# A change to a kernel

A Trainium2 kernel in raw Bass. Each change is traced through the code before it is run; then its result is given, and at the end why.

## The inputs

From the reference program:

~~~python
D_MODEL = 1024
BATCH = 1
SEQ = 1024
DEPTH = 1
DEC_BATCH = 8
DEC_SEQ = 8
PAST_LEN = 8192
PAGE_SIZE = 128
HEAD_DIM = 64
N_HEADS_A = D_MODEL // 128
WIDTH_A = N_HEADS_A * HEAD_DIM
WIDTH_B = D_MODEL - WIDTH_A
MIX_WIDTH = WIDTH_A + WIDTH_B
DILATED_BRANCHES = ((128, 1), (512, 4), (2048, 16))
WIN_MAX = 2048
CONV_WIDTH = 31
D_FF = 2816
N_MEM = 256
N_HEADS_X = 4
HEAD_DIM_X = D_MODEL // N_HEADS_X
EPS = 1e-6
kernel_name = 'hybrid_dilated_conformer_decoder_step'
_drawn_inputs = setup_inputs
def setup_inputs(seed: int = 0) -> dict:
    key = jax.random.key(seed)
    ks = iter(jax.random.split(key, 48))
    nrm = lambda shape, scale: jax.random.normal(next(ks), shape, jnp.float32) * scale
    gain = lambda shape: 1.0 + nrm(shape, 0.02)
    w_buf = min(WIN_MAX, PAST_LEN)
    L = DEPTH
    return {
        'x_prompt': nrm((BATCH, SEQ, D_MODEL), 1.0),
        'x_sample': nrm((DEC_BATCH, DEC_SEQ, D_MODEL), 1.0),
        'mem_prompt': nrm((BATCH, N_MEM, D_MODEL), 1.0),
        'cache_win_k': nrm((L, DEC_BATCH, w_buf, N_HEADS_A, HEAD_DIM), 1.0),
        'cache_win_v': nrm((L, DEC_BATCH, w_buf, N_HEADS_A, HEAD_DIM), 1.0),
        'cache_conv': nrm((L, DEC_BATCH, CONV_WIDTH - 1, WIDTH_B), 0.5),
        'cache_mem_k': nrm((L, DEC_BATCH, N_MEM, N_HEADS_X, HEAD_DIM_X), 1.0),
        'cache_mem_v': nrm((L, DEC_BATCH, N_MEM, N_HEADS_X, HEAD_DIM_X), 1.0),
        'ffn1_norm': gain((L, D_MODEL)),
        'ffn1_gate': nrm((L, D_MODEL, D_FF), D_MODEL ** -0.5),
        'ffn1_up': nrm((L, D_MODEL, D_FF), D_MODEL ** -0.5),
        'ffn1_down': nrm((L, D_FF, D_MODEL), D_FF ** -0.5),
        'mix_norm': gain((L, D_MODEL)),
        'w_in': nrm((L, D_MODEL, 3 * WIDTH_A + 2 * WIDTH_B), D_MODEL ** -0.5),
        'conv_w': nrm((L, CONV_WIDTH, WIDTH_B), CONV_WIDTH ** -0.5),
        'conv_b': nrm((L, WIDTH_B), 0.02),
        'conv_ln_g': gain((L, WIDTH_B)),
        'conv_ln_b': nrm((L, WIDTH_B), 0.02),
        'w_out': nrm((L, MIX_WIDTH, D_MODEL), MIX_WIDTH ** -0.5),
        'xattn_norm': gain((L, D_MODEL)),
        'mem_norm': gain((L, D_MODEL)),
        'w_cq': nrm((L, D_MODEL, N_HEADS_X * HEAD_DIM_X), D_MODEL ** -0.5),
        'w_ck': nrm((L, D_MODEL, N_HEADS_X * HEAD_DIM_X), D_MODEL ** -0.5),
        'w_cv': nrm((L, D_MODEL, N_HEADS_X * HEAD_DIM_X), D_MODEL ** -0.5),
        'w_co': nrm((L, N_HEADS_X * HEAD_DIM_X, D_MODEL), (N_HEADS_X * HEAD_DIM_X) ** -0.5),
        'ffn2_norm': gain((L, D_MODEL)),
        'ffn2_gate': nrm((L, D_MODEL, D_FF), D_MODEL ** -0.5),
        'ffn2_up': nrm((L, D_MODEL, D_FF), D_MODEL ** -0.5),
        'ffn2_down': nrm((L, D_FF, D_MODEL), D_FF ** -0.5),
        'final_norm': gain((D_MODEL,)),
    }
def setup_inputs(seed=0):
    import zlib
    import numpy as np
    out = dict(_drawn_inputs(seed))
    spreads = {}
    factors = {'ffn1_norm': 6.81,
     'mix_norm': 2.694,
     'conv_b': 3.682,
     'conv_ln_g': 50.52,
     'conv_ln_b': 59.304,
     'xattn_norm': 23.089,
     'mem_norm': 8.644,
     'ffn2_norm': 26.368,
     'final_norm': 25.104,
     'cache_win_k': 2.756,
     'cache_win_v': 3.339}
    for name, (base, spread) in spreads.items():
        noise = np.random.default_rng([zlib.crc32(name.encode()), seed]).standard_normal(out[name].shape)
        drawn = base * np.exp(spread * noise) if base else spread * noise
        out[name] = __import__('jax').numpy.asarray(drawn.astype(out[name].dtype))
    for name, factor in factors.items():
        out[name] = (out[name] * factor).astype(out[name].dtype)
    return out
~~~

## The kernel

This version passes the check below. Parts that the changes do not touch are left out, as marked.

~~~python
from collections import defaultdict
from contextlib import ExitStack
import concourse.bass as bass
import numpy as np
from concourse import mybir
F32 = mybir.dt.float32
F32R = mybir.dt.float32r
ALU = mybir.AluOpType
ACT = mybir.ActivationFunctionType
AX = mybir.AxisListType
P = 128
D = 1024
KT = D // P
SEQ, NB, TS = 1024, 8, 8
TSAMP = NB * TS
# ... lines 16 to 25 left out
NMEM, HX, HDX = 256, 4, 256
# ... lines 27 to 33 left out
QT = SEQ // P
# ... lines 35 to 77 left out
def decoder_layer(nc, I, O):
# ... lines 79 to 85 left out
    mix = nc.dram_tensor("mix_scratch", (KT * P, T), F32).ap()
# ... lines 87 to 105 left out
    with ExitStack() as g:
        alloc(g, "gap", [P, GAP])
        with ExitStack() as f:
            xtok = alloc(f, "xtok", [P, QT, D])
            squared = alloc(f, "squared", [P, 8, D])
        with ExitStack() as f:
            ytok = alloc(f, "ytok", [P, QT + 1, D])
# ... lines 113 to 123 left out
        with ExitStack() as f:
            gain = alloc(f, "gain", [P, D])
# ... lines 126 to 130 left out
        with ExitStack() as f:
            mh = alloc(f, "mh", [P, KT, NMEM], F32R)
            ml = alloc(f, "ml", [P, KT, NMEM], F32R)
            mem_gain = alloc(f, "mem_gain", [P, D])
# ... lines 135 to 138 left out
            xlast = alloc(f, "xlast", [TSAMP, D])
            vvT = alloc(f, "vvT", [P, KT, NMEM])
            kvT = alloc(f, "kvT", [P, KT, NMEM])
            kvtok = alloc(f, "kvtok", [P, 2, D])
# ... lines 143 to 209 left out
    with ExitStack() as g:
# ... lines 211 to 217 left out
        cqc = alloc(g, "cqc", [P, 4, KT, HX * TS])
        cq = alloc(g, "cq", [P, KT, TSAMP])
        below = alloc(g, "below", [P, GAP + 2 * KT * T - 6 * SEQ - 4 * KT * NMEM - 6 * NMEM - 20 - KT * (4 * HX * TS + TSAMP)])
        cV = alloc(g, "cV", [P, 4, 2, D])
        mix_end = alloc(g, "mix_end", [P, NC * KT * 384 - 8 * D])
        cK = alloc(g, "cK", [P, 2, 2, D])
        cV13 = alloc(g, "cV13", [P, 2, D])
        Xb = Xs[:, 0:3 * NMEM].rearrange("p (a n) -> p a n", n=NMEM)
        XT = Xs[:, 3 * NMEM:5 * NMEM].rearrange("p (a k c) -> p a k c", a=2, k=2)
        cO = Xs[:, 0:D]
        cPT = XT[:, 1]
    with ExitStack() as g:
        cV1 = [alloc(g, "cV12", [P, 2, D]), alloc(g, "cV10", [P, 2, D]), alloc(g, "cV11", [P, 2, D])]
# ... lines 231 to 233 left out
    ps = ctx.enter_context(nc.psum_tensor("ps", [P, 8, 512], F32))
# ... lines 235 to 242 left out
    W = {n: I[n].rearrange("o (k p) n -> p (o k) n", p=P) for n in
         ("ffn1_gate", "ffn1_up", "ffn2_gate", "ffn2_up", "w_in", "w_out", "w_cq", "w_ck", "w_cv", "w_co")}
    DOWN = {n: I[n].rearrange("o f n -> (o f) n") for n in ("ffn1_down", "ffn2_down")}
# ... lines 246 to 264 left out
    class Sems:
        def __init__(self, tag, shared=None, base=None):
            self.tag, self.made, self.base = tag, {} if shared is None else shared, defaultdict(int, base or {})
# ... lines 268 to 271 left out
    S = {n: Sems(n) for n in ("st", "mk", "conv", "pa", "sa", "xa", "xs")}
# ... lines 273 to 281 left out
    of_ffn = {f"in{q}": 16 * (2 + 1 + 3 * REST) for q in range(4)} | {
        "whi": NP + NS * REST, "lo": NP + NS * REST, "mix": 8 * REST, "gate": 12, "pp": 28 * REST, "up": 12 * REST,
# ... lines 284 to 294 left out
        S[n] = Sems("g", shared, base)
# ... lines 296 to 299 left out
    x_tok = I["x_prompt"].rearrange("b t d -> (b t) d")
    xs_tok = I["x_sample"].rearrange("b t d -> (b t) d")
    mem_tok = I["mem_prompt"].rearrange("b t d -> (b t) d")
    rows = [("ffn1_norm", G_FFN1, 8), ("mix_norm", G_MIX, 8), ("xattn_norm", G_X, 8), ("mem_norm", G_MEM, 8),
            ("ffn2_norm", G_FFN2, 8), ("final_norm", G_FIN, 8), ("conv_b", V_CB, 4), ("conv_ln_g", V_LG, 4),
            ("conv_ln_b", V_LB, 4)]
    cache_conv = I["cache_conv"].rearrange("o (a b) t c -> (b t) (o a) c", b=4)
    new_conv_s = OUT["new_conv_sample"].rearrange("o (a b) t c -> (b t) (o a) c", b=4)
    new_conv_p = OUT["new_conv_prompt"].rearrange("o b t c -> (o b t) c")
    win_p = {n: OUT[f"new_win_{n}_prompt"].rearrange("o b (t p) h e -> p (o b t) (h e)", p=P) for n in "kv"}
    win_s = {n: OUT[f"new_win_{n}_sample"].rearrange("o b t h e -> (o b t) (h e)") for n in "kv"}
    mem_o = {n: OUT[f"new_mem_{n}_prompt"].rearrange("o b (t p) h e -> p (o b t) (h e)", p=P) for n in "kv"}
    win_c = {n: I[f"cache_win_{n}"].rearrange("o b w h e -> (o b) w (h e)") for n in "kv"}
    mem_c = {n: I[f"cache_mem_{n}"].rearrange("o b (p j) h e -> (o b) p j (h e)", j=2) for n in "kv"}
    wsteps = [(p, t) for p in range(2) for t in range(QT)]
    WN, WP = len(wsteps), len(wsteps) // 2
    xsteps = [(p, t) for p in range(2) for t in range(QT)]
# ... lines 317 to 322 stand in the diff
    SJ = SQ * (KG + 2)
    KD = (OB // 2 + 1) * 16
    VD = (OB // 2 + 2) * 16
    def key_job(q, g):
        return q * KG + 2 * max(q - 1, 0) + g
    def prob_job(q):
        return key_job(q + 1, KG) if q + 1 < SQ else SJ - 2
    def turns(n):
        p, t = wsteps[n]
        own = [("p", h, 0) for h in range(2)]
        early = {0: [("k", 0, 0), ("k", 0, 1)], 1: [("f", 0, 0), ("f", 0, 1)], WP - 1: [("v", 1, 0), ("v", 1, 1)],
# ... lines 334 to 376 left out
    def mix_halves():
        seq = [("tile", 0)]
        for k in range(1, KT):
            seq += [("tile", k), ("lo", k - 1)]
        return seq + [("lo", KT - 1)]
# ... lines 382 to 394 left out
    def _(sp):
        def load_unit(parity, split_needed, src, dst=None):
            sp.wait_ge(w_split, split_needed)
            sp.dma_start(raw[:, parity] if dst is None else dst, src).then_inc(raw_full[parity], 16)
        def ffn_loads(name, s):
# ... lines 400 to 407 left out
            lo, mix_ = s.base["lo"], s.base["mix"]
# ... lines 409 to 411 left out
            for q in range(4):
                sp.wait_ge(s["lo"], lo + q + 1)
                load_pair(1, q, 0)
            for q in (0, 1, 2, 3):
                sp.wait_ge(s["lo"], lo + 4 + q + 1)
                load_down(q, 0)
            def rest(i):
                row = i * (2 * P) + 2 * P
                for n, q in enumerate((0, 2, 1, 3)):
                    sp.wait_ge(s["lo"], i * NS + (lo + NP - ND + n + 1))
                    load_pair(0, q, row)
                for w in range(2):
                    for q, need in ((2, 5), (3, 6), (0, 0), (1, 7)):
                        if need:
                            sp.wait_ge(s["lo"], i * NS + (lo + NP + 7 * w + need))
# ... lines 427 to 455 left out
                sp.dma_start(mixin[:, c, q * kn:(q + 1) * kn, 0:n], src[q * kn * P:(q + 1) * kn * P, c0:c0 + n]
                             .rearrange("(k p) t -> p k t", p=P)).then_inc(s[name], 16)
        L = S["load"]
        def load_tile(m):
            n, t = tile_rows(m), m - MT
            src = mem_tok[m * P:m * P + n, :] if m < MT else x_tok[t * P:t * P + n, :] if t < QT else xs_tok
            sp.dma_start(tokens_of(m), src).then_inc(L[f"in{group_of(m)}"], 16)
        def load_kv(u):
            if u >= 4:
                sp.wait_ge(w_split, u - 1)
            sp.dma_start(raw[:, u % 4] if u % 4 < 2 else raw_far[:, u % 4 - 2],
# ... lines 467 to 474 stand in the diff
        load_tile(MT + 2)
        load_kv(2)
        load_tile(MT + 3)
        load_kv(3)
        for t in range(4, QT + 1):
            load_tile(MT + t)
            if t in (5, 7):
                load_kv(4 + (t == 7))
        for name, c0, n in rows:
            v = I[name]
            v = v.rearrange("(k p) -> k p", p=P) if name == "final_norm" else v.rearrange("o (k p) -> (o k) p", p=P)
            sp.dma_start(small[c0:c0 + n, :], v).then_inc(L["small"], 16)
        sp.dma_start(taps_in[:], I["conv_w"].rearrange("o t c -> (o t) c")).then_inc(L["small"], 16)
# ... lines 488 to 493 left out
        sp.wait_ge(N1["lo"], N1.base["lo"] + NP + NS * REST)
# ... lines 495 to 500 left out
        def load_bias(i, p):
            sp.dma_start(pb[:, p], I["prompt_bias"][4 * i + 2 * p:4 * i + 2 * p + 2, :, :].rearrange("h p n -> p h n")
# ... lines 503 to 515 left out
        for i in range(1, H // 4):
            for p in range(2):
                sp.wait_ge(A["s_full"], i * WN + WP * (p + 1))
# ... lines 519 to 524 left out
        sp.dma_start(sbias[:], I["sample_bias"]).then_inc(B["bias"], 16)
# ... lines 526 to 545 left out
        with sp.Fori(0, NB // 2 - 1) as i:
            for q in range(2):
                sp.wait_ge(B["s_full"], i * 2 + (q + 2))
                load_keys(i * 2 + (q + 1), (q + 1) % 2)
                load_values(i * 2 + q, q, i * (2 * TS) + q * TS)
        sp.wait_ge(B["s_full"], NB)
# ... lines 552 to 554 left out
        M = S["so"]
# ... lines 556 to 584 left out
        Y = S["xs"]
# ... lines 586 to 594 left out
        sp.dma_start(cq[:], zx[:, SEQ:T].rearrange("(k p) t -> p k t", p=P)).then_inc(Y["q_in"], 16)
# ... lines 596 to 610 left out
        sp.wait_ge(X["o_full"], XN + QT * HX)
# ... lines 612 to 617 left out
        for p in range(2):
            sp.wait_ge(X[f"ost{p}"], 16 * (HX // 2) + 16)
        for n in (4, 5):
            load_sample_values(n)
        M = S["sc"]
# ... lines 623 to 629 left out
        sp.dma_start(gain[:], I["final_norm"].unsqueeze(0).to_broadcast([P, D])
# ... lines 631 to 640 left out
    def _(pool):
# ... lines 642 to 648 left out
        def split(src, filled, full, m, hi, lo, slot_sem, slot_need, hi_here=True):
# ... lines 650 to 655 left out
            pool.tensor_tensor(lo, src, hi.bitcast(F32), ALU.subtract).then_inc(w_split, 1)
        def ffn_split(name, s):
            lo, mix_, pp, dn = s.base["lo"], s.base["mix"], s.base["pp"] + 28, s.base["down"]
            def cut(q, r, n):
                pool.tensor_copy(ring_hi(r), quadrant(q)).then_inc(s["whi"], 1)
                pool.wait_ge(s["whi"], n)
                pool.tensor_tensor(ring_lo(r), quadrant(q), ring_hi(r).bitcast(F32), ALU.subtract).then_inc(s["lo"], 1)
            for n in range(NP):
# ... lines 664 to 669 left out
                cut(q, n % RING, lo + n + 1)
            def rest(i):
# ... lines 672 to 682 left out
                def cut_next(q, n):
                    slot_free(n)
                    cut(q, n % RING, i * NS + (lo + NP + n + 1))
# ... lines 686 to 737 left out
        def sum_samples(k):
            C = S["conv"]
# ... lines 740 to 763 left out
        def memory_split():
            L = S["load"]
# ... lines 766 to 769 left out
        def sort_classes():
            A = S["pa"]
            for i in range(H // 4):
                for p in range(2):
# ... lines 774 to 778 left out
                    for src, dst in ((kTp, kc), (vT, vc)):
                        if p == 0 and dst is kc:
# ... lines 781 to 797 left out
    def _(pe):
        pe.sem_inc(unit_done, SLOTS)
        pe.sem_inc(S["f1"]["pp"], 28)
        pe.sem_inc(S["pa"]["s_full"], WN)
        pe.sem_inc(S["sa"]["s_full"], 2)
# ... lines 803 to 807 left out
        def ffn(s, sn, beside_last=None, beside_first=None, out=None):
            lo, sg, hid, res = s.base["lo"], s.base["sg"], s.base["hid"], s.base["res"]
            def product(out, r, k0, k1, a_hi, a_lo, first, last, more=False):
                for k in range(k0, k1):
                    mm = three(out, ring_hi(r)[:, k - k0], ring_lo(r)[:, k - k0], a_hi(k), a_lo(k), first and k == k0,
                               last and k == k1 - 1, more)
                return mm
            def plain(w, c, f):
                c0, n = CHUNKS[c]
                j = 6 * w + 2 * c + f
                if c == 0:
                    pe.wait_ge(s["lo"], lo + 4 * w + 2 * f + 2)
                if j < 4:
                    if out is not None:
# ... lines 822 to 833 left out
            def down(it, lo_need, hid_need, bank, by_rows, beside=None):
                for j in range(NC * KT):
# ... lines 836 to 840 left out
                    if d % 4 == 0 and c == 0:
                        pe.wait_ge(s["lo"], lo_need(d // 4))
# ... lines 843 to 845 left out
                    if beside is not None and j == 2:
# ... lines 847 to 852 left out
                    if beside is not None:
                        beside(c, d)
            def halved(i, beside=None):
                pp, cp, ad = s.base["pp"] + 28, s.base["up"], s.base["part"]
                for w in range(2):
                    one, two, three_ = ((0, 2, 4), (6, 4, 2))[w]
                    for m in range(7):
                        n = 7 * w + m
                        pe.wait_ge(s["lo"], i * NS + (lo + NP + n + 1))
# ... lines 862 to 865 left out
                        for c in range(2):
# ... lines 867 to 878 left out
                            if m == 0:
                                mm = product(ps[:, one + c, 0:CW], n % RING, 0, 4, lambda k: hh[:, k, x0:x1],
                                             lambda k: hl[:, k, x0:x1], True, True)
                            elif m == 1:
                                mm = product(ps[:, three_ + c, 0:CW], n % RING, 0, 4, lambda k: th[:, 0, k, x0:x1],
                                             lambda k: tl[:, 0, k, x0:x1], True, True)
                            elif m == 2:
                                mm = product(ps[:, one + c, 0:CW], n % RING, 0, 4, lambda k: th[:, 1, k, x0:x1],
                                             lambda k: tl[:, 1, k, x0:x1], False, True, True)
                            elif m == 3:
                                mm = product(ps[:, two + c, 0:CW], n % RING, 4, 8, lambda k: hh[:, k, x0:x1],
                                             lambda k: hl[:, k, x0:x1], True, True)
                            elif m == 4:
                                mm = product(ps[:, one + c, 0:CW], n % RING, 0, 4, lambda k: hh[:, k, y0:y1],
                                             lambda k: hl[:, k, y0:y1], False, True, True)
                            elif m == 5:
                                mm = product(ps[:, three_ + c, 0:CW], n % RING, 0, 4, lambda k: th[:, 2, k, x0:x1],
                                             lambda k: tl[:, 2, k, x0:x1], False, True, True)
                            else:
                                mm = product(ps[:, one + c, 0:CW], n % RING, 4, 8, lambda k: hh[:, k, y0:y1],
                                             lambda k: hl[:, k, y0:y1], False, True, True)
                            mm.then_inc(s["pp"], 1)
                down(i + 1, lambda h: i * NS + (lo + NP + 16 + 2 * h if beside is None else lo + NP + 18),
                     lambda c: i * 8 + (hid + 6 + (6 if c == 0 else 8)),
                     (lambda j: 4 + j % 4) if beside is not None else (lambda j: (4, 5, 2, 3)[j % 4]),
                     beside is not None, beside)
            for w in range(2):
                for c in range(NC):
                    for f in range(2):
                        plain(w, c, f)
                        if beside_first is not None and (w, c, f) == (0, 0, 1):
                            beside_first()
            pe.wait_ge(s["rstd"], s.base["rstd"] + 24)
            down(0, lambda h: lo + 10 + 2 * h, lambda c: hid + 2 * c + 2, lambda j: 4 + j % 4, False)
            if beside_last is None:
# ... lines 914 to 919 left out
        def proj(name, s, nunits, chunks, ah, al, h_need, beside_last=None, first=0):
            u0 = UNIT[name]
            nc_ = len(chunks)
            def four(i, beside=None):
                for w in range(4):
# ... lines 925 to 935 left out
                    if beside is not None:
                        beside(w)
            if beside_last is None:
# ... lines 939 to 1013 left out
        L, Z, C, M = S["load"], S["st"], S["conv"], S["mk"]
        def mem_turn():
            for m in range(MT):
                pe.wait_ge(Z["scaled"], m + 1)
# ... lines 1018 to 1020 left out
            mm.then_inc(Z["mt"], 1)
        def x_turn(t):
            n, m = tile_rows(MT + t), MT + t
            pe.wait_ge(L[f"in{group_of(m)}"], 48)
            for h in range(2):
                if t >= 1:
                    pe.wait_ge(L["xin_free"], L.base["xin_free"] + 2 * t + h - 1)
                for k in range(4):
                    kk = 4 * h + k
                    mm = pe.transpose(ps[:, 4 + h, k * P:k * P + n], tokens_of(m)[:, kk * P:(kk + 1) * P],
                                      ident[0:n, 0:n])
                mm.then_inc(L["xt"], 1)
        def spread(t):
            n, c = tile_rows(MT + t), t // 3
            pe.wait_ge(Z["diag"], t + 1)
            if t == 0:
                pe.wait_ge(L["vecs"], L.base["vecs"] + 2)
            if c == 2:
                pe.wait_ge(S["n1"]["t"], S["n1"].base["t"] + KT)
            pe.matmul(ps[:, rs_bank(c), t % 3 * P:t % 3 * P + n], ones[0:n, :], diag[0:n, t, 0:n], start=True,
                      stop=True).then_inc(Z["spread"], 1)
        def kv_unit(u):
            pe.wait_ge(w_split, u + 3)
            if u >= 4:
# ... lines 1045 to 1051 stand in the diff
        def kv_tokens(j):
            src = (kvT, vvT)[j]
            pe.wait_ge(M["kv_free"], 8 * (j + 1))
            pe.wait_ge(S["n1"]["t"], S["n1"].base["t"] + NC * KT)
            for g_ in range(4):
                t, h = divmod(g_, 2)
                if 4 * j + g_ >= 2:
                    pe.wait_ge(M["tok"], 4 * j + g_ - 1)
                for k in range(4):
                    mm = pe.transpose(ps[:, 6 + g_ % 2, k * P:(k + 1) * P], src[:, 4 * h + k, t * P:(t + 1) * P],
                                      ident[:])
# ... lines 1063 to 1065 left out
            pe.transpose(ps[:, 7, 0:60], small[:], ident[0:60, 0:60])
            for k in range(CT):
                mm = pe.transpose(ps[:, 7, 64 + k * CONVW:64 + (k + 1) * CONVW], taps_in[:, k * P:(k + 1) * P],
                                  ident[0:CONVW, 0:CONVW])
            mm.then_inc(L["vecs_t"], 1)
        def turn_cache():
            pe.wait_ge(C["cc_in"], 16)
            for k in range(CT):
                for a in range(2):
                    mm = pe.transpose(ps[:, 6 + k // 2, ((k % 2) * 2 + a) * 120:((k % 2) * 2 + a) * 120 + 120],
                                      cc_in[:, a, k * P:(k + 1) * P], ident[0:120, 0:120])
# ... lines 1077 to 1086 stand in the diff
        for t in range(3):
            spread(t)
        kv_unit(6)
        for t in range(3, 6):
            spread(t)
        for u in range(7, 9):
            kv_unit(u)
        for t in range(6, QT + 1):
            spread(t)
        for u in range(9, 16):
            kv_unit(u)
# ... lines 1098 to 1136 left out
        for i in range(H // 4):
# ... lines 1138 to 1150 left out
            def scores(n):
# ... lines 1152 to 1169 left out
                mm.then_inc(A["s_full"], 1)
# ... lines 1171 to 1235 left out
        pe.wait_ge(B["qz"], 2)
        for i in range(NB // SQ):
# ... lines 1238 to 1250 left out
            def scores(q, k):
# ... lines 1252 to 1269 left out
                if last:
                    mm.then_inc(B["s_full"], 1)
# ... lines 1272 to 1311 left out
                    probabilities(q - 1, 1)
                scores(q, CT - 1)
            values(SQ - 2)
            probabilities(SQ - 1, 0)
            probabilities(SQ - 1, 1)
            turn_output(SQ - 2)
            values(SQ - 1)
            turn_output(SQ - 1)
        arrive(pe)
        out_proj("w_out", S["so"], S["nx"])
        arrive(pe)
        query_proj(S["nx"])
# ... lines 1324 to 1329 stand in the diff
            pe.wait_ge(Y[("t_freea", "t_freed")[m % 2]], 2 * n + m // 2 + 1)
            for k in range(2):
                for j in range(2):
                    mm = pe.transpose(ps[:, key_turn_bank(n, m), k * 256 + j * P:k * 256 + (j + 1) * P],
                                      cK[:, n % 2, j, (2 * m + k) * P:(2 * m + k + 1) * P], ident[:])
            mm.then_inc(Y["t_full"], 1)
        for i in range(HX // 2):
            def xscores(n):
                p, t = xsteps[n]
                if t == 0:
                    pe.wait_ge(X[f"in{p}"], i * 48 + 48)
                pe.wait_ge(X["e"], i * XN + (n + 1))
# ... lines 1342 to 1344 left out
                mm.then_inc(X["s_full"], 1)
# ... lines 1346 to 1359 left out
                mm.then_inc(X["o_full"], 1)
            pe.wait_ge(NX["free"], NX.base["free"] + 4 + 2 * NC * 4 - 2)
            xscores(0)
            xscores(1)
            pe.wait_ge(NX["free"], NX.base["free"] + 4 + 2 * NC * 4)
            for n in range(XN):
                if n + 2 < XN:
                    xscores(n + 2)
                xturn(n)
                if n >= 1:
                    xvalues(n - 1)
# ... lines 1371 to 1377 stand in the diff
                turn_key_group(n, m)
        def pair_scores(n):
            pe.wait_ge(Y["t_freea"], 2 * n + 5)
            pe.wait_ge(Y["t_freed"], 2 * n + 5)
            if n % 4 == 0:
                pe.wait_ge(Y["qc"], n + 4)
                pe.wait_ge(Y["e"], n // 4 + 1)
            for k in range(KT):
                for b in (n % 4, n % 4 + 1):
                    mm = pe.matmul(ps[32 * b:32 * b + 32, 2, 0:NMEM], cqc[:, b, k, :], cKT[:, b, k, :],
                                   start=(k == 0), stop=(k == KT - 1))
            mm.then_inc(Y["s_full"], 2)
        def sample_values(i):
# ... lines 1391 to 1397 left out
            else:
                pe.wait_ge(X["in0"], 16 * 3 * (HX // 2) + 64)
# ... lines 1400 to 1406 left out
        def turn_sample_output(i):
            pe.wait_ge(Y["ov"], 2 * i + 2)
            pe.wait_ge(Y["oe"], i * HX + 1)
# ... lines 1410 to 1445 left out
    def _(act):
# ... lines 1447 to 1451 left out
        def ffn(s, begun=0):
# ... lines 1453 to 1461 left out
                    k, c = divmod(q - 24, 2)
                    act.wait_ge(s["gate"], pg + 12)
                    act.copy(part(hh, k, 1, c), ps[:, 2 + c, 0:CW]).then_inc(s["var"], 1)
            def hi(j):
                c, f = divmod(j, 2)
                c0, n = CHUNKS[c]
                act.wait_ge(s["prod"], prod + j + 1)
                act.copy(hidh[:, f, c0:c0 + n], ps[:, (6 + j) % 4, 0:n]).then_inc(s["hhi"], 1)
            for j in range(begun, 2):
                first_silu(s, j)
            for j in range(2, 6):
# ... lines 1473 to 1483 stand in the diff
            for q in range(24, 32):
                turned(q)
            def halved(i):
                def keep(w, m, dst, bank):
                    for c in range(2):
                        act.wait_ge(s["pp"], i * 28 + (pp + 14 * w + 2 * m + c + 1))
                        act.copy(part(dst, *((0, 0), (1, 1), (1, 0))[m], c), ps[:, bank + c, 0:CW]).then_inc(s["up"], 1)
                def silu_sum(n, f, t):
                    for c in range(2):
                        act.wait_ge(s["part"], i * 12 + (ad + 2 * n + c + 1))
                        act.activation(part(gated, f, t, c), part(gated, f, t, c), ACT.Silu).then_inc(s["sg"], 1)
# ... lines 1495 to 1558 left out
        def mix_norm(s, res):
# ... lines 1560 to 1568 left out
            def root(c):
                n = CHUNKS[c][1]
                act.wait_ge(s["summed"], s.base["summed"] + c + 1)
                act.activation(mix_sums[:, c, 0:n], ps[:, mix_sum_bank(c), 0:n], ACT.Sqrt, bias=eps, scale=1.0 / D
# ... lines 1573 to 1607 left out
        def tap_samples(k):
            C = S["conv"]
# ... lines 1610 to 1620 left out
        def ln_squares():
            C, N = S["conv"], S["ln"]
# ... lines 1623 to 1626 left out
        def ln_roots():
            C, N = S["conv"], S["ln"]
# ... lines 1629 to 1631 left out
        def ln_end(c):
            C = S["conv"]
# ... lines 1634 to 1661 left out
        def split_input(s):
            for c, (c0, n) in enumerate(CHUNKS):
                kn = KT // len(MIX[c])
                for k in range(KT):
                    if k % kn == 0:
                        act.wait_ge(s[MIX[c][k // kn]], s.base[MIX[c][k // kn]] + 16)
                    if s is S["sc"] and c == NC - 1 and k == 0:
                        act.wait_ge(S["xs"]["oe"], 2 * HX + 1)
                        act.sem_inc(met, 1)
                    act.copy(hh[:, k, c0:c0 + n], mixin[:, c, k, 0:n]).then_inc(s["hi"], 1)
        def out_norm(s, sn, beside_last=None):
# ... lines 1673 to 1687 left out
            for what, a, *b in out_tail():
                if what == "x":
                    square(a)
                elif what == "inv":
                    n = CHUNKS[a][1]
                    act.wait_ge(sn["summed"], sn.base["summed"] + a + 1)
                    act.activation(rs[:, a, 0:n], ps[:, 5 + a, 0:n], ACT.Sqrt, bias=eps, scale=1.0 / D
                                   ).then_inc(sn["std"], 1)
                    if a == NC - 1 and beside_last is not None:
# ... lines 1697 to 1726 left out
        L, Z, M, N1 = S["load"], S["st"], S["mk"], S["n1"]
        def squares(m):
            n = tile_rows(m)
            act.wait_ge(L[f"in{group_of(m)}"], 32 if m < MT else 48)
            if m >= 8:
                act.wait_ge(Z["ssq"], m - 7)
            act.activation(squared[0:n, m % 8, :], tokens_of(m), ACT.Square, accum_out=tstat[0:n, 0, m:m + 1]
                           ).then_inc(Z["ssq"], 1)
        def root(m):
            n = tile_rows(m)
            act.wait_ge(Z["var"], m + 1)
            act.activation(tstat[0:n, 1, m:m + 1], tstat[0:n, 1, m:m + 1], ACT.Sqrt).then_inc(Z["std"], 1)
# ... lines 1739 to 1757 left out
        def on_diagonal(t):
            n, m = tile_rows(MT + t), MT + t
            act.wait_ge(Z["inv"], m + 1)
            act.activation(diag[0:n, t, 0:n], ident[0:n, 0:n], ACT.Copy, scale=tstat[0:n, 2, m:m + 1]
                           ).then_inc(Z["diag"], 1)
# ... lines 1763 to 1768 left out
        act.wait_ge(Z["mt"], 1)
        for k in range(KT):
            act.copy(mh[:, k, :], ps[:, k // 2, k % 2 * NMEM:(k % 2 + 1) * NMEM]).then_inc(Z["mhi"], 1)
# ... lines 1772 to 1799 left out
        C = S["conv"]
# ... lines 1801 to 1908 left out
        Y = S["xs"]
# ... lines 1910 to 1914 left out
        for i in range(HX // 2):
# ... lines 1916 to 1962 left out
        F, Y = S["fin"], S["ys"]
# ... lines 1964 to 1972 left out
        def y_root(t):
            n = P if t < QT else TSAMP
            act.wait_ge(Y["var"], Y.base["var"] + t + 1)
            act.activation(ystat[0:n, 3, t:t + 1], ystat[0:n, 2, t:t + 1], ACT.Sqrt, bias=eps[0:n], scale=1.0 / D
# ... lines 1977 to 1981 left out
    def _(dve):
        def ffn(s, sn, beside_last=None):
            pg, pp, cp, ad, sg, prod, hhi, hid, dn = (
                s.base[n] for n in ("gate", "pp", "up", "part", "sg", "prod", "hhi", "hid", "down"))
            pp += 28
            step = [s.base["sq"]]
            def then(out, a, b, op, after, done=None):
                if after:
                    dve.wait_ge(s["sq"], after)
                dve.tensor_tensor(out, a, b, op).then_inc(s["sq"], 1)
                step[0] += 1
                return step[0]
            def cast_wait(q):
                dve.wait_ge(s["var"], s.base["var"] + q + 1)
# ... lines 1996 to 2002 stand in the diff
                h21, l21, h22, l22 = (lambda c, x=x, t=t: part(x, k + 4, t, c).bitcast(F32)
                                      for t in range(2) for x in (hh, hl))
                if k == 2:
                    dve.wait_ge(S["mk"]["kvst"], 32)
                for c in range(2):
                    if k:
                        dve.wait_ge(s["rstd"], s.base["rstd"] + 6 * k - 2 + c + 1)
                    at = then(a[c], h22(c), h12(c), ALU.subtract, 0)
                    at = then(a[c], a[c], l22(c), ALU.add, at)
                    dve.wait_ge(s["sq"], at)
                    dve.tensor_tensor(a[c], a[c], l12(c), ALU.subtract).then_inc(s["summed"], 1)
                for c in range(2):
                    cast_wait(6 * k + c)
                    if k:
                        dve.wait_ge(s["rstd"], s.base["rstd"] + 6 * k - 4 + c + 1)
                    at = then(b[c], a[c], h11(c), ALU.add, 0)
# ... lines 2019 to 2024 stand in the diff
                    at = then(a[c], h21(c), b[c], ALU.subtract, 0)
# ... lines 2026 to 2031 stand in the diff
                k, c = divmod(n, 2)
                out = ps[:, 2 + c, 0:CW]
                h11, l11, h12, l12 = (part(x, k, t, c).bitcast(F32) for t in range(2) for x in (hh, hl))
                if n < 2:
                    dve.wait_ge(s["hid"], hid + 6)
                else:
                    dve.wait_ge(s["rstd"], s.base["rstd"] + 24 + n - 1)
                at = then(out, h12, h11, ALU.subtract, 0)
                at = then(out, out, l12, ALU.add, at)
                dve.wait_ge(s["sq"], at)
                dve.tensor_tensor(out, out, l11, ALU.subtract).then_inc(s["summed"], 1)
# ... lines 2043 to 2045 left out
            def product(j):
                c, f = divmod(j, 2)
                c0, n = CHUNKS[c]
                out = ps[:, (6 + j) % 4, 0:n]
                dve.wait_ge(s["gate"], pg + 6 + j + 1)
                dve.wait_ge(s["sg"], sg + j + 1)
                dve.tensor_tensor(out, out, gated[:, f, c0:c0 + n], ALU.mult).then_inc(s["prod"], 1)
            def lo(j):
                c, f = divmod(j, 2)
                c0, n = CHUNKS[c]
                dve.wait_ge(s["hhi"], hhi + j + 1)
                dve.tensor_tensor(hidl[:, f, c0:c0 + n], ps[:, (6 + j) % 4, 0:n], hidh[:, f, c0:c0 + n].bitcast(F32),
                                  ALU.subtract).then_inc(s["hid"], 1)
            def residual(it, bank, by_rows, beside):
                for j in range(NC * KT):
                    if by_rows:
                        c, d = divmod(j, KT)
                    else:
                        c, d = j % (NC * KT // 2) // 4, j // (NC * KT // 2) * 4 + j % 4
                    c0, n = CHUNKS[c]
                    dve.wait_ge(s["down"], it * (NC * KT) + (dn + j + 1))
                    dve.scalar_tensor_tensor(out=x[:, d, c0:c0 + n], in0=ps[:, bank(j), 0:n], scalar=0.5,
                                             in1=x[:, d, c0:c0 + n], op0=ALU.mult, op1=ALU.add
                                             ).then_inc(s["res"], 1)
# ... lines 2070 to 2082 stand in the diff
                lo(j)
                lo(j + 1)
            def beside_first(c, d, j):
                if j % 4 == 3:
                    last_difference(j // 4)
                    if j > 3:
                        last_low(j // 4 - 1)
            residual(0, lambda j: 4 + j % 4, False, beside_first)
            for n in range(6, 8):
                last_difference(n)
                last_low(n - 1)
            last_low(7)
            def halved(i, beside=None):
# ... lines 2096 to 2103 left out
                def hidden(n, bank, f, t):
# ... lines 2105 to 2121 left out
                hidden(0, 4, 0, 0)
                summed(1, 1, lambda c: ps[:, 4 + c, 0:CW], 6, lambda c: part(parts, 1, 1, c))
                hidden(1, 4, 1, 1)
                summed(1, 2, lambda c: ps[:, 2 + c, 0:CW], 2, lambda c: part(parts, 1, 0, c))
                hidden(2, 2, 1, 0)
                hidden(3, 6, 0, 1)
                residual(i + 1, (lambda j: 4 + j % 4) if beside is not None else (lambda j: (4, 5, 2, 3)[j % 4]),
                         beside is not None, beside)
            if beside_last is None:
# ... lines 2131 to 2142 left out
        def add_proj(name, s, sn, gain):
# ... lines 2144 to 2164 left out
            def lo(j):
                c, k = divmod(j, KT)
                c0, n = CHUNKS[c]
                dve.wait_ge(sn["hi"], sn.base["hi"] + j + 1)
                dve.tensor_tensor(hl[:, k, c0:c0 + n], ps[:, 4 + j % 2, 0:n], hh[:, k, c0:c0 + n].bitcast(F32),
                                  ALU.subtract).then_inc(sn["h"], 1)
# ... lines 2171 to 2175 left out
            for what, a, *b in out_tail():
# ... lines 2177 to 2183 left out
                else:
                    for j in range(a, b[0]):
# ... lines 2186 to 2192 left out
                        dve.scalar_tensor_tensor(out=ps[:, 4 + j % 2, 0:n], in0=x[:, k, c0:c0 + n],
                                                 scalar=vecs[:, gain + k:gain + k + 1], in1=rs[:, c, 0:n],
                                                 op0=ALU.mult, op1=ALU.mult).then_inc(sn["t"], 1)
                        if k >= 1:
                            lo(j - 1)
                    if b[0] % KT == 0:
                        lo(b[0] - 1)
# ... lines 2200 to 2205 left out
        L, Z, C, N1 = S["load"], S["st"], S["conv"], S["n1"]
        def variance(m):
            n = tile_rows(m)
            dve.wait_ge(Z["ssq"], m + 1)
            dve.tensor_scalar(tstat[0:n, 1, m:m + 1], tstat[0:n, 0, m:m + 1], 1.0 / D, EPS, ALU.mult, ALU.add
                              ).then_inc(Z["var"], 1)
        def inverse(m):
            n = tile_rows(m)
            dve.wait_ge(Z["std"], m + 1)
            dve.reciprocal(tstat[0:n, 2, m:m + 1], tstat[0:n, 1, m:m + 1]).then_inc(Z["inv"], 1)
            dve.wait_ge(Z["inv"], m + 1)
# ... lines 2217 to 2229 left out
        def x_tile(j):
            c, k = divmod(j, KT)
            c0, n = CHUNKS[c]
            if k == 0:
                dve.wait_ge(Z["spread"], 3 * (c + 1))
# ... lines 2235 to 2244 left out
        for m in range(MT):
            inverse(m)
            if m == 0:
                dve.wait_ge(S["mk"]["gain"], 16)
            dve.scalar_tensor_tensor(out=kvtok[:, m, :], in0=kvtok[:, m, :], scalar=tstat[:, 2, m:m + 1],
                                     in1=mem_gain[:], op0=ALU.mult, op1=ALU.mult).then_inc(Z["scaled"], 1)
        for k in range(KT):
            dve.wait_ge(Z["mhi"], k - k % 2 + 2)
            dve.tensor_tensor(ml[:, k, :], ps[:, k // 2, k % 2 * NMEM:(k % 2 + 1) * NMEM], mh[:, k, :].bitcast(F32),
                              ALU.subtract).then_inc(Z["mlo"], 1)
# ... lines 2255 to 2270 left out
        dve.wait_ge(S["mk"]["mkst"], 16)
        dve.wait_ge(S["mk"]["tok"], 8)
# ... lines 2273 to 2363 left out
        dve.memset(Qc[:], 0.0).then_inc(S["sa"]["qz"], 1)
        dve.wait_ge(S["sa"]["qz"], 1)
        for i in range(H // 4):
            def mask(n, h):
# ... lines 2368 to 2371 left out
                if h == 0:
                    dve.wait_ge(A["s_full"], i * WN + (WN + n + 1))
# ... lines 2374 to 2378 left out
            def normalise(n):
# ... lines 2380 to 2383 left out
                dve.tensor_tensor(O2[:, n % 2], ps[:, 6 + n % 2, 0:P].rearrange("p (h e) -> p h e", e=HD),
                                  stat[:, n % 4, 2, :].unsqueeze(2).to_broadcast([P, 2, HD]), ALU.mult
# ... lines 2386 to 2416 left out
        dve.tensor_tensor(halves[:], ident[:, 0:64], ident[:, 64:P], ALU.add).then_inc(B["qz"], 1)
# ... lines 2418 to 2420 left out
        for i in range(NB // SQ):
            def queries(q):
                dve.wait_ge(B["s_full"], i * SQ + (q + 2))
# ... lines 2424 to 2433 left out
            def new_keys():
                dve.wait_ge(B["s_full"], i * SQ + 2)
# ... lines 2436 to 2441 left out
            def mask(q):
                dve.wait_ge(B["s_full"], i * SQ + (q + 3))
# ... lines 2444 to 2485 left out
                    prob_evac(q - 1)
            mask(SQ - 1)
            normalise(SQ - 1)
            prob_evac(SQ - 1)
            output(SQ - 2)
            output(SQ - 1)
        arrive(dve)
        add_proj("w_out", S["so"], S["nx"], G_X)
        arrive(dve)
        X = S["xa"]
        dve.sem_inc(X["o_free"], 2)
        for p in range(2):
# ... lines 2498 to 2503 stand in the diff
                            ps[:, key_turn_bank(n, m), :].rearrange("p (k c) -> p k c", k=2)).then_inc(Y["t_freed"], 1)
        for i in range(HX // 2):
            def xmax(n):
                dve.wait_ge(X["s_full"], i * XN + (n + 1))
                dve.tensor_reduce(xstat[:, n % 4, 0:1], ps[:, n % 2, 0:NMEM], AX.X, ALU.max).then_inc(X["mx"], 1)
                dve.wait_ge(X["mx"], i * XN + (n + 1))
                dve.tensor_scalar(xstat[:, n % 4, 1:2], xstat[:, n % 4, 0:1], -(HDX ** -0.5), None, ALU.mult
                                  ).then_inc(X["m"], 1)
            def xnorm(n):
                dve.wait_ge(X["e"], i * XN + (n + 3))
                dve.reciprocal(xstat[:, n % 4, 3:4], xstat[:, n % 4, 2:3]).then_inc(X["r"], 1)
# ... lines 2515 to 2522 left out
                dve.tensor_copy(xo[:, p, :, t * P:(t + 1) * P], ps[:, 4 + n % 2, 0:2 * P]
                                .rearrange("p (k c) -> p k c", c=P)).then_inc(X["o_free"], 1)
            xmax(0)
            xmax(1)
            xnorm(0)
            for n in range(XN):
                if n + 2 < XN:
                    xmax(n + 2)
                if n + 1 < XN:
                    xnorm(n + 1)
                if n >= 1:
# ... lines 2534 to 2551 stand in the diff
                    keys_evac(n, m)
            dve.wait_ge(Y["s_full"], i * 4 + 6)
            dve.tensor_reduce(cstat[:, 0:1], ps[:, 2, 0:NMEM], AX.X, ALU.max).then_inc(Y["mx"], 1)
            dve.wait_ge(Y["mx"], i + 1)
            dve.tensor_scalar(cstat[:, 1:2], cstat[:, 0:1], -(HDX ** -0.5), None, ALU.mult).then_inc(Y["m"], 1)
            if i == 0:
                keys_evac(4, 1)
            dve.wait_ge(Y["e"], i + 2)
            dve.reciprocal(cstat[:, 3:4], cstat[:, 2:3]).then_inc(Y["r"], 1)
            dve.wait_ge(Y["r"], i + 1)
# ... lines 2562 to 2568 stand in the diff
                keys_evac(5, 1)
                keys_evac(5, 3)
            dve.wait_ge(Y["ot"], i + 1)
            for h in range(HX):
                src = ps[:, 6 + h // 2, (h % 2) * 2 * P:(h % 2 + 1) * 2 * P].rearrange("p (k b c) -> p k b c", k=2, b=4)
                dst = mixin[:, NC - 1, 2 * h:2 * h + 2, SEQ - 768 + 32 * i:SEQ - 768 + 32 * i + 32]
                dve.tensor_copy(dst.rearrange("p k (b t) -> p k b t", t=TS), src[:, :, :, h * TS:(h + 1) * TS]
                                ).then_inc(Y["oe"], 1)
        arrive(dve)
        add_proj("w_co", S["sc"], S["n2"], G_FFN2)
        F, Y = S["fin"], S["ys"]
        def y_variance(t):
# ... lines 2581 to 2584 left out
        def y_out(t):
# ... lines 2586 to 2589 left out
            for h in range(2):
                dve.scalar_tensor_tensor(out=ytok[0:n, t, 512 * h:512 * h + 512], in0=ps[0:n, y_bank(t) + h, :],
                                         scalar=ystat[0:n, 4, t:t + 1], in1=gain[0:n, 512 * h:512 * h + 512],
# ... lines 2593 to 2605 left out
_INS = ["x_prompt", "x_sample", "mem_prompt", "cache_win_k", "cache_win_v", "cache_conv", "cache_mem_k",
        "cache_mem_v", "ffn1_norm", "ffn1_gate", "ffn1_up", "ffn1_down", "mix_norm", "w_in", "conv_w", "conv_b",
        "conv_ln_g", "conv_ln_b", "w_out", "xattn_norm", "mem_norm", "w_cq", "w_ck", "w_cv", "w_co", "ffn2_norm",
        "ffn2_gate", "ffn2_up", "ffn2_down", "final_norm"]
_OUTS = [("y_prompt", (1, SEQ, D)), ("y_sample", (NB, TS, D)),
         ("new_win_k_prompt", (1, 1, SEQ, H, HD)), ("new_win_v_prompt", (1, 1, SEQ, H, HD)),
         ("new_conv_prompt", (1, 1, PAD, WA)),
         ("new_mem_k_prompt", (1, 1, NMEM, HX, HDX)), ("new_mem_v_prompt", (1, 1, NMEM, HX, HDX)),
# ... lines 2614 to 2630 left out
~~~

## The check

Each version is built for the chip and then run in the instruction-level simulator with its race detector on. The run must end, and the outputs must be finite and agree with the reference within bounds. A version can fail by a data race, a semaphore race, a deadlock, NaN or inf, wrong values, a read of memory that it has not written, or a refusal by the build. The simulator fills memory that was never written with NaN and refuses most reads of bytes that still belong to an earlier tile.

## Change 1, to the kernel above

~~~diff
--- before.py
+++ after.py
@@ -317,6 +317,7 @@
     XN = len(xsteps)
     EARLY = ({(0, 6 + g): g for g in range(8)} | {(1, g): 8 + g for g in range(4)}
              | {(1, 5 + g): 12 + g for g in range(4)})
+    LAID = {(0, 14): 0, (0, 15): 1, (1, 4): 2, (1, 9): 3}
     def key_turn_bank(n, m):
         return m % 2 + (6 if n < 4 else 0)
     KG = 3 * CT
@@ -467,8 +468,8 @@
                          W[("w_ck", "w_cv")[u // 8]][:, :, u % 8 * P:(u % 8 + 1) * P]).then_inc(L[KV_FULL[u % 4]], 16)
         for m in range(MT):
             load_tile(m)
+        sp.dma_start(mem_gain[:], I["mem_norm"].to_broadcast([P, D])).then_inc(S["mk"]["gain"], 16)
         load_kv(0)
-        sp.dma_start(mem_gain[:], I["mem_norm"].to_broadcast([P, D])).then_inc(S["mk"]["gain"], 16)
         load_tile(MT)
         load_kv(1)
         load_tile(MT + 1)
@@ -1045,7 +1046,7 @@
                 pe.wait_ge(M["kv_free"], u - 3)
             for k in range(KT):
                 if u == 0:
-                    pe.wait_ge(Z["mlo"], k + 1)
+                    pe.wait_ge(Z["mlo"], k - k % 2 + 2)
                 mm = three(ps[:, u % 4, 0:NMEM], unit_hi(u % 4)[:, k], unit_lo(u % 4)[:, k], mh[:, k], ml[:, k], k == 0,
                            k == KT - 1)
             mm.then_inc(unit_done, 1)
@@ -1077,10 +1078,9 @@
             mm.then_inc(C["cct"], 1)
         mem_turn()
         x_turn(0)
-        x_turn(1)
-        for t in range(2, QT + 1):
-            if t != 7:
-                kv_unit(t - 2 if t < 7 else 5)
+        for t in range(1, QT + 1):
+            if t not in (2, 7):
+                kv_unit((0, 0, 0, 1, 2, 3, 4, 4, 5)[t])
             x_turn(t)
             if t == 5:
                 turn_vectors()
@@ -1324,6 +1324,7 @@
         arrive(pe)
         X, NX, Y = S["xa"], S["nx"], S["xs"]
         pe.sem_inc(X["o_full"], XN)
+        pe.sem_inc(Y["s_full"], 2)
         def turn_key_group(n, m):
             if m == 0:
                 pe.wait_ge(Y[f"k{n % 2}"], 16 * (n // 2 + 1))
@@ -1371,7 +1372,6 @@
                 if (i, n) in EARLY:
                     turn_key_group(*divmod(EARLY[i, n], 4))
             xvalues(XN - 1)
-        pe.sem_inc(Y["s_full"], 2)
         pe.sem_inc(Y["o_full"], 1)
         def turn_keys(n):
             for m in range(4):
@@ -1473,11 +1473,11 @@
                 for q in range(3 * j - 6, 3 * j - 3):
                     turned(q)
                 first_silu(s, j)
-            for q in range(12, 18):
+            for q in range(12, 16):
                 turned(q)
             for j in range(2):
                 hi(j)
-            for q in range(18, 24):
+            for q in range(16, 24):
                 turned(q)
             for j in range(2, 6):
                 hi(j)
@@ -1996,7 +1996,7 @@
             def low(q, out, a, b):
                 cast_wait(q)
                 dve.tensor_tensor(out, a, b.bitcast(F32), ALU.subtract).then_inc(s["rstd"], 1)
-            def differences(k):
+            def differences(k, hidden=None):
                 a = [ps[:, 4 + c, 0:CW] for c in range(2)]
                 b = [ps[:, 6 + c, 0:CW] for c in range(2)]
                 h11, l11, h12, l12 = (lambda c, x=x, t=t: part(x, k, t, c).bitcast(F32) for t in range(2) for x in (hh, hl))
@@ -2019,6 +2019,9 @@
                     dve.wait_ge(s["sq"], at)
                     dve.tensor_tensor(b[c], b[c], l11(c), ALU.add).then_inc(s["summed"], 1)
                     low(6 * k + c, tl[:, 0, k, c * CW:(c + 1) * CW], a[c], th[:, 0, k, c * CW:(c + 1) * CW])
+                if hidden is not None:
+                    for j in range(2):
+                        hidden[0](j)
                 for c in range(2):
                     cast_wait(6 * k + 2 + c)
                     dve.wait_ge(s["rstd"], s.base["rstd"] + 6 * k + c + 1)
@@ -2026,6 +2029,9 @@
                     dve.wait_ge(s["sq"], at)
                     dve.tensor_tensor(a[c], a[c], l21(c), ALU.add).then_inc(s["summed"], 1)
                     low(6 * k + 2 + c, tl[:, 1, k, c * CW:(c + 1) * CW], b[c], th[:, 1, k, c * CW:(c + 1) * CW])
+                if hidden is not None:
+                    for j in range(2):
+                        hidden[1](j)
                 for c in range(2):
                     low(6 * k + 4 + c, tl[:, 2, k, c * CW:(c + 1) * CW], a[c], th[:, 2, k, c * CW:(c + 1) * CW])
             def last_difference(n):
@@ -2070,13 +2076,8 @@
                     if beside is not None:
                         beside(c, d, j)
             dve.wait_ge(sn["h"], sn.base["h"] + NC * KT)
-            for k in range(3):
-                differences(k)
-            for j in range(2):
-                product(j)
-            for j in range(2):
-                lo(j)
-            differences(3)
+            for k in range(4):
+                differences(k, (product, lo) if k == 2 else None)
             for j in range(2, 6, 2):
                 product(j)
                 product(j + 1)
@@ -2498,6 +2499,15 @@
             dve.sem_inc(X[f"ost{p}"], 16)
         Y = S["xs"]
         dve.sem_inc(Y["t_freed"], 1)
+        def sample_queries(i, h):
+            if h == 0:
+                dve.wait_ge(Y["s_full"], 4 * i + 2)
+            if i == 0 and h == 0:
+                dve.wait_ge(Y["qz"], 1)
+                dve.wait_ge(Y["q_in"], 16)
+            dve.tensor_copy(cqc[:, :, 2 * h:2 * h + 2, h * TS:(h + 1) * TS],
+                            cq[:, 2 * h:2 * h + 2, 32 * i:32 * i + 32].rearrange("p k (b t) -> p b k t", b=4)
+                            ).then_inc(Y["qc"], 1)
         def keys_evac(n, m):
             dve.wait_ge(Y["t_full"], 4 * n + m + 1)
             dve.tensor_copy(cKT[:, n % 4, 2 * m:2 * m + 2, :],
@@ -2534,18 +2544,12 @@
                     xout(n - 1)
                 if EARLY.get((i, n), 0) % 2:
                     keys_evac(*divmod(EARLY[i, n], 4))
+                if (i, n) == (0, 5):
+                    dve.memset(cqc[:], 0.0).then_inc(Y["qz"], 1)
+                if (i, n) in LAID:
+                    sample_queries(0, LAID[i, n])
             xout(XN - 1)
         dve.sem_inc(Y["oe"], 1)
-        dve.memset(cqc[:], 0.0).then_inc(Y["qz"], 1)
-        dve.wait_ge(Y["qz"], 1)
-        dve.wait_ge(Y["q_in"], 16)
-        def sample_queries(i):
-            dve.wait_ge(Y["s_full"], 4 * i + 2)
-            for h in range(HX):
-                dve.tensor_copy(cqc[:, :, 2 * h:2 * h + 2, h * TS:(h + 1) * TS],
-                                cq[:, 2 * h:2 * h + 2, 32 * i:32 * i + 32].rearrange("p k (b t) -> p b k t", b=4)
-                                ).then_inc(Y["qc"], 1)
-        sample_queries(0)
         for i in range(2):
             for n in ((), range(6, 8))[i]:
                 for m in (1, 3):
@@ -2562,7 +2566,8 @@
             dve.tensor_scalar(cS[:], cS[:], cstat[:, 3:4], None, ALU.mult).then_inc(Y["p"], 1)
             if i == 0:
                 keys_evac(4, 3)
-                sample_queries(1)
+                for h in range(HX):
+                    sample_queries(1, h)
             dve.wait_ge(Y["o_full"], i + 2)
             dve.tensor_copy(cO[:, 512:D], ps[:, 5, :]).then_inc(Y["ov"], 1)
             if i == 0:
~~~

### Trace

1. Hunks in order.
 - `LAID` is a new table placing four query copies at (0,14), (0,15), (1,4), (1,9).
 - The `mem_gain` DMA moves ahead of `load_kv(0)` on SP.
 - `kv_unit(0)` changes its wait on `Z["mlo"]`.
 - PE setup: `kv_unit(0)` moves ahead of `x_turn(1)`.
 - PE: `sem_inc(Y["s_full"], 2)` moves ahead of the prompt cross attention.
 - ACT: `hi(0)`, `hi(1)` move from after `turned(17)` to after `turned(15)`.
 - DVE: `product(0..1)` and `lo(0..1)` move inside `differences(2)`.
 - DVE: `sample_queries(i, h)` is split by head. The `cqc` memset goes to (0,5), the first four copies to the `LAID` places, and the second four stay after `keys_evac(4, 3)`.

2. `mem_gain` load. Neither it nor `load_kv(0)` has a wait (`if u >= 4`), and they increment different semaphores, `gain` and `L[KV_FULL[0]]`. DVE still waits `gain` 16. No reader relies on the order of the two DMAs, so the swap is neutral.

3. Setup order on PE. The range is t = 1..8 and the tuple has nine entries: t=1 gives unit 0, t=2 none, t=3 gives 1, t=4 gives 2, t=5 gives 3, t=6 gives 4, t=7 none, t=8 gives 5. Units 6 to 15 follow as before. Each unit occurs once, so the `unit_done` total holds.

4. Could `kv_unit(0)` collide in PSUM with the memory split? It writes bank 0 columns 0:256. DVE's `ml` reads for k=0 and k=1 are both in bank `k // 2` = 0, and the PSUM page makes same-bank access by two engines an error even at disjoint columns. The wait at k=0 is now `0 - 0 + 2` = 2, so both reads are over. ACT's bank 0 copies precede them, because DVE waits `mhi` 2. At k=7 the wait is 7-1+2 = 8, reachable with eight increments. Unit 1 writes bank 1 only after that. The new wait covers exactly the exposure that the earlier start opens.

5. Could it hang? `mlo` needs `mhi`, which needs `Z["mt"]` from `mem_turn`, already issued by PE. DVE's printed path from `scaled` to `mlo` has no wait on `xt`, and ACT's from `mt` to `mhi` has none either. `w_split` 3 comes from Pool. `load_kv(0)` on SP has no wait. Lines ahead of these loops in ACT and DVE are left out; nothing printed makes them need `x_turn(1)`. `x_turn(1)` still waits `xin_free` 1 and 2, which `x_turn(0)` feeds. No cycle shows.

6. FFN, DVE against ACT. `summed` runs in q order: for k=2, q=12,13 in the first loop, 14,15 in the second, 16,17 in the third. By hand:
 - DVE sums 12, 13. ACT `turned(12)`, `turned(13)`.
 - DVE `cast_wait(12)`, sum 14, `low(12)`; then 13, sum 15, `low(13)`.
 - DVE `product(0)`, `product(1)`. ACT does `turned(14)`, `turned(15)`, then `hi(0)` on `prod` 1 and `hi(1)` on `prod` 2.
 - DVE `cast_wait(14)`, needing `var` 15, and `cast_wait(15)`, needing 16. Both come from casts that ACT issues before `hi(0)`.
 - DVE sums 16, 17, then `lo(0)`, `lo(1)` on `hhi` 1, 2, given by `hi`, whose products are done.
 - DVE `low(16)` needs `var` 17. ACT reaches `turned(16)` after `hi(1)`, and its sum is complete.
 Had `hi` come after `turned(17)`, this would still move; as written it does too. No cycle.

7. Are the gates of `product(0)` reachable? It wants `gate` pg+7 and `sg` +1. ACT issues every `first_silu` up to j=5 among turned 0..11, before q=12. PE's `plain` j=6 and 7 go to banks 2 and 3, where the products read; those banks were last used for j=2, 3, whose silus precede. PE needs none of DVE's k=2 results for that. The PE wait lines inside `plain` are left out. Satisfiable on the printed text.

8. Banks in the interleave. DVE's products and `lo` use banks 2, 3; differences use 4, 5 (a) and 6, 7 (b). While ACT reads bank 2 in `hi(0)`, DVE works in 4 to 7. While ACT reads 4 or 5 in `turned(16)`, `turned(17)`, DVE is in `low(14)`, `low(15)` (banks 6, 7), in sum 17, in `lo` (banks 2, 3), or, while ACT reads 5, in `low(16)` (bank 4). Sum 17 writes bank 5, and `turned(17)` waits for it. `lo(0)` reads bank 2 after `hhi` 1. No shared bank.

9. Counts and overlaid storage. The `rstd` order is still low 12..17; `product` and `lo` touch neither `sq` nor `rstd`. `differences(3)` first waits `rstd` 17+c, given by `low(16)`, `low(17)`. Does `hidh`, `hidl` or any earlier write run ahead of the `kvst` 32 wait? That wait opens `differences(2)`, before `product(0)`, so both `hi` and `lo` still follow it.

10. `s_full` early. PE alone is seen to increment it. The floor 2 meets only `4*0+2`; other printed waits are 6 and above (`i*4+6`, `4*1+2`). The increment precedes the xscores loop on PE, so DVE at (0,14) passes. Pairs 0 and 2 raise it to 6, after which `sample_queries(1, 0)` may overwrite `cqc`; heads 1 to 3 follow on the same engine. `qc` totals 4 then 8, matching `n + 4` for n=0, 4.

11. `cqc` memset at (0,5): are its bytes free? From the size of `below`, what comes before `cqc` sums to 6*SEQ + 4*KT*NMEM + 6*NMEM + 20 words, disjoint by allocation from `cqc`, and the whole lies over gap, `hh` and `hl`. The last readers there would be PE's `query_proj` matmuls. DVE has passed `X["s_full"]`, incremented by a later PE matmul; the TensorE page gives matmuls completing in program order. So the old bytes are released. The copies wait `qz` 1, as a same-engine overwrite should, and `q_in` 16. The `cq` DMA stands on SP before the printed `X["o_full"]` wait; lines 586 to 594 are left out, so its own gate cannot be checked. Both operands are fp32 SBUF, legal for DVE.

12. What did `qc` 4 formerly imply? It put `pair_scores(0)` after DVE's `xout(15)`. Now it is reached at (1,9), and `t_freed` 5 also comes early. Can bank 2 still be in use? `pair_scores` follows `xvalues(15)` on PE; scores sit in 0, 1, and `xout` reads banks 4, 5. Turned probabilities must be evacuated before `xvalues` can read them, though those exact bank lines are left out. DVE's late `xout` is in bank 5, PE's `pair_scores` in bank 2. `cqc` is complete at `qc` 4, its memset included.

13. `LAID` reach: XN is 16, so n = 14, 15, 4, 9 all occur, and none is an `EARLY` key. Order h=0,1,2,3 holds, so the h=0 waits cover the rest.

14. Weighing. No fault was met. The riskiest new access is the `cqc` memset during prompt cross attention, closed by DVE's preceding wait on `X["s_full"]`; beside it the earlier `kv_unit(0)` write to bank 0 is closed by `k - k % 2 + 2`. The remaining doubt is in unseen SP, ACT and PE waits. The forecast is that the version passes.

Verdict before the run: it passes the check (chance of passing: 83 in 100).

### Result

The version passed the check.

## Why change 1 passed

A near version failed with a data race:

~~~text
PsumBankConflict: PSUM bank conflict (core 0): PE WRITE(ps) and the earlier DVE READ(ps) both use PSUM bank 0, partitions 0-31, and nothing orders them: the earlier instruction is DVE instruction #8 and engine PE is only synchronized with DVE instructions through #7.
Prior Instruction I-14296 : DVE TensorTensor wait:S[st_mhi]>=2 out=[dt.float32r@ml_set+256:[[2048, 128], [1, 256]]] in=[dt.float32@ps_set+256:[[4096, 128], [1, 256]], dt.float32@mh_set+256:[[2048, 128], [1, 256]]] op=AluOpType.subtract  update:S[st_mlo]++1
[cut]
~~~

From that version to this one:

~~~diff
--- before.py
+++ after.py
@@ -1047,5 +1047,5 @@
             for k in range(KT):
                 if u == 0:
-                    pe.wait_ge(Z["mlo"], k + 1)
+                    pe.wait_ge(Z["mlo"], k - k % 2 + 2)
                 mm = three(ps[:, u % 4, 0:NMEM], unit_hi(u % 4)[:, k], unit_lo(u % 4)[:, k], mh[:, k], ml[:, k], k == 0,
                            k == KT - 1)
~~~

The easiest place to break is PSUM bank 0 during setup. Change 1 issues `kv_unit(0)` right after `x_turn(0)`, while DVE may still be splitting the memory tile. Unit 0 writes `ps[:, u % 4, 0:NMEM]`, bank 0. DVE's `ml` subtracts read `ps[:, k // 2, ...]`, so k=0 and k=1 both read bank 0, at columns 0 and 256. The PSUM page makes any two engines on one bank and quadrant collide, even at disjoint columns.

The near version waited `k + 1`, so its first matmul needed `mlo` 1 only. The message shows what was left open: DVE instruction #8, reading `ps_set+256` and incrementing `st_mlo`, is the k=1 subtract, and PE was synchronized only through #7. The new wait `k - k % 2 + 2` gives 2 at k=0, so both reads of bank 0 are complete. ACT's two bank 0 copies are covered as well, since DVE first waits `mhi` 2. At k=7 the wait is 8, which the eight increments reach.

The kernel before change 1 also had `k + 1`, but `x_turn(1)` stood in front, with its waits on `xin_free` 1 and 2. Those likely ordered PE behind the DVE reads; the incrementing lines are left out.

The trace in hindsight. Step 4 decided it: it names the two reads of bank 0, the collision at disjoint columns, and the value 2 at k=0. The near version's message confirms that account. Step 14 ranked the `cqc` memset first and put this write beside it, yet both were closed.

One sentence of step 8 is too narrow: `hi(0)` waits for `prod` 1 only, so while ACT reads bank 2 DVE may still be in `product(1)`, bank 3, and not only in banks 4 to 7. The banks still differ, so its conclusion holds. Steps 5, 7, 11 and 12 rested partly on left-out lines: the setup lines of ACT and DVE, the waits in `plain`, the storage under `cqc` with the gate of the `cq` load, and the turned probability banks. The pass settles these doubts for the simulator; the chip was not run.

To carry over. When a matmul group is moved ahead of a block whose waits stood between it and another engine's PSUM reads, count every read in the destination bank, disjoint columns included, and check that the first matmul's wait covers the last of them.
